# A change to a kernel

A Trainium2 kernel in Tile. Each change is traced through the code before it is run; then its result is given, and at the end why.

## The inputs

From the reference program:

~~~python
D_MODEL = 1024
BATCH = 1
SEQ = 512
DEPTH = 1
MEM_LEN = 256
POOL_WIDTH = D_MODEL // 2
POOL_WINDOWS = (2, 4, 8, 16)
POOL_GROUPS = len(POOL_WINDOWS)
POOL_GROUP_WIDTH = POOL_WIDTH // POOL_GROUPS
DIFF_HEADS = 4
DIFF_HEAD_DIM = 64
DIFF_V_DIM = 2 * DIFF_HEAD_DIM
Q_WIDTH = DIFF_HEADS * 2 * DIFF_HEAD_DIM
ATTN_WIDTH = DIFF_HEADS * DIFF_V_DIM
MIX_WIDTH = POOL_WIDTH + ATTN_WIDTH
IN_PROJ_WIDTH = POOL_WIDTH + 2 * Q_WIDTH + ATTN_WIDTH + MIX_WIDTH
Q_BLOCK = 128
ROPE_THETA = 10000.0
CROSS_HEADS = 4
CROSS_HEAD_DIM = D_MODEL // CROSS_HEADS
D_FF = 4 * D_MODEL
NORM_EPS = 1e-6
NEG_BIG = -1e30
kernel_name = "hybrid_pool_diffattn_gated_block"
_drawn_inputs = setup_inputs
def setup_inputs(seed: int = 0) -> dict:
    key = jax.random.key(seed)
    ks = jax.random.split(key, 24)
    f32 = jnp.float32
    def nrm(k, shape, scale):
        return jax.random.normal(k, shape, f32) * scale
    def gain(k, shape):
        return 1.0 + 0.02 * jax.random.normal(k, shape, f32)
    L = DEPTH
    return {
        "x": jax.random.normal(ks[0], (BATCH, SEQ, D_MODEL), f32),
        "mem": jax.random.normal(ks[1], (BATCH, MEM_LEN, D_MODEL), f32),
        "g_mix": gain(ks[2], (L, D_MODEL)),
        "w_in": nrm(ks[3], (L, D_MODEL, IN_PROJ_WIDTH), D_MODEL ** -0.5),
        "w_pool": nrm(ks[4], (L, POOL_GROUPS, POOL_GROUP_WIDTH, POOL_GROUP_WIDTH), POOL_GROUP_WIDTH ** -0.5),
        "pool_scale": gain(ks[5], (L, POOL_WIDTH)),
        "lambda_q1": nrm(ks[6], (L, DIFF_HEAD_DIM), 0.1),
        "lambda_k1": nrm(ks[7], (L, DIFF_HEAD_DIM), 0.1),
        "lambda_q2": nrm(ks[8], (L, DIFF_HEAD_DIM), 0.1),
        "lambda_k2": nrm(ks[9], (L, DIFF_HEAD_DIM), 0.1),
        "g_subln": gain(ks[10], (L, DIFF_V_DIM)),
        "w_out": nrm(ks[11], (L, MIX_WIDTH, D_MODEL), MIX_WIDTH ** -0.5),
        "g_cross": gain(ks[12], (L, D_MODEL)),
        "g_mem": gain(ks[13], (L, D_MODEL)),
        "w_cq": nrm(ks[14], (L, D_MODEL, D_MODEL), D_MODEL ** -0.5),
        "w_ckv": nrm(ks[15], (L, D_MODEL, 2 * D_MODEL), D_MODEL ** -0.5),
        "w_co": nrm(ks[16], (L, D_MODEL, D_MODEL), D_MODEL ** -0.5),
        "g_mlp": gain(ks[17], (L, D_MODEL)),
        "w_up": nrm(ks[18], (L, D_MODEL, D_FF), D_MODEL ** -0.5),
        "w_down": nrm(ks[19], (L, D_FF, D_MODEL), D_FF ** -0.5),
        "g_final": gain(ks[20], (D_MODEL,)),
    }
def setup_inputs(seed=0):
    import zlib
    import numpy as np
    out = dict(_drawn_inputs(seed))
    spreads = {}
    factors = {'g_mix': 4.334,
     'pool_scale': 8.0,
     'lambda_q1': 6.903,
     'lambda_k2': 8.0,
     'g_subln': 24.222,
     'g_cross': 8.0,
     'g_mem': 8.0,
     'g_mlp': 12.853,
     'g_final': 8.795}
    for name, (base, spread) in spreads.items():
        noise = np.random.default_rng([zlib.crc32(name.encode()), seed]).standard_normal(out[name].shape)
        drawn = base * np.exp(spread * noise) if base else spread * noise
        out[name] = jnp.asarray(drawn.astype(out[name].dtype))
    for name, factor in factors.items():
        out[name] = (out[name] * factor).astype(out[name].dtype)
    return out
~~~

## The kernel

This version passes the check below. Parts that the changes do not touch are left out, as marked.

~~~python
import heapq
import math
from contextlib import ExitStack, nullcontext
import numpy as np
import concourse.bass as bass
import concourse.tile as tile
from concourse import mybir
from concourse._compat import with_exitstack
F32 = mybir.dt.float32
F32R = mybir.dt.float32r
AF = mybir.ActivationFunctionType
ALU = mybir.AluOpType
AX = mybir.AxisListType
P = 128
T = 512
D = 1024
KC = D // P
NT = T // P
M = 256
MT = M // P
FF = 4096
NG = FF // (P * KC)
H = 4
EPS = 1e-6
LAM_INIT = 0.8 - 0.6 * math.exp(-0.3 * 0)
WINDOWS = (2, 4, 8, 16)
PAD = 16
START, SPACE, SOFTMAX, ATTEND, FINISH, POOLING = 20, 6, 15, 3, 6, 23
MEMIN, EARLY, LATE = 16, [4, 5, 6, 0, 1], [2, 7, 3]
WARM = 8
ON_POOL = (1, 3, 5, 7), (1, 3, 5)
STAT1, STATM, TURN = 16, 20, 5
RIGHT_START, RIGHT_SPACE = 12, 10
CO_ORDER = 0, 4, 1, 5, 2, 6, 3, 7
PARTS = "A11", "A12", "A21", "A22"
ORDER = "A11", "A12", "s1", "s2", "s3", "A22", "s4"
CHAIN_ORDER = "A11", "s3", "s2", "A12", "s1", "A22", "s4"
CHAIN_LIST = "A11", "s3", "s1", "s2", "A12", "A22", "s4"
FIRST_ORDER = "A11", "s1", "A12", "s2", "s3", "A22", "s4"
DOWN_ORDER = "A11", "s1", "s2", "A12", "s3", "s4", "A22"
PLAN = "k0 q0 q1 k1 q2 q3 g4 k2 g5 g6 k3 g7 u0 u1 u2 u3 g0 g1 g2 g3"
G_MIX, G_CROSS, G_MEM, G_MLP, PSCALE, GSUB, LAMS = 0, 8, 16, 24, 32, 36, 37
NG_COL = LAMS
NVEC = 4 * 64
COS, SIN, MASK, RCNT = 0, 512, 1024, 1536
NCST = RCNT + 4 * PAD
@with_exitstack
def block_kernel(ctx: ExitStack, tc: tile.TileContext, x0g, xT, memT, wv, wm, wst, wcq, wdn, wckv, wpool, vecs, csts, idn, gfin, out):
    nc = tc.nc
    ctx.enter_context(tc.manual_schedule(engines={mybir.EngineType.PE}))
    pool = ctx.enter_context(tc.tile_pool(name="sb", bufs=1))
    first, early = ExitStack(), ExitStack()
    stage = first.enter_context(tc.tile_pool(name="stage", bufs=1))
    apool = early.enter_context(tc.tile_pool(name="early", bufs=1))
    mid, late = {}, {}
    psum = ctx.enter_context(tc.tile_pool(name="ps", bufs=1, space=bass.MemoryType.PSUM))
    nc.scalar.add_instruction(
        mybir.InstLoadActFuncSet(
            name=nc.get_next_instruction_name(), act_func_set_id=6, ins=[], outs=[],
            engine=mybir.EngineType.Activation,
# ... lines 61 to 63 left out
    def nm(s):
        uid[0] += 1
        return f"{s}_{uid[0]}"
    EARLY_TAGS = ("at", "gate", "padu", "pad", "cst")
    STAGE_TAGS = ("tmp", "ss", "rstd", "rrow", "rscr", "ssm", "mrstd")
    LATE_TAGS = ("tmp", "mraw", "mhl", "sums", "few", "raws")
    MID_TAGS = ("mfac", "mraw")
    def sb(tag, shape, bufs, dt=F32):
        if tag in MID_TAGS and not late:
            return mid["pool"].tile(shape, dt, tag=tag, name=nm(tag), bufs=bufs)
        if tag in STAGE_TAGS and not late:
            return stage.tile(shape, dt, tag=tag, name=nm(tag), bufs=bufs)
        p = apool if tag in EARLY_TAGS else late["pool"] if tag in LATE_TAGS else pool
        return p.tile(shape, dt, tag=tag, name=nm(tag), bufs=bufs)
    def tmp(dt=F32):
        return sb("tmp", [P, T], 3 if late else 10, dt)
    def small(n=1):
        return sb("small", [P, 4], 24)[:, :n]
    def pair(tag, bufs):
        return sb(tag, [P, 2, T], bufs, F32R)
    def ps(tag, bufs):
        return psum.tile([P, T], F32, tag=tag, name=nm(tag), bufs=bufs)
    def acc():
        return ps("acc", 2)
    def f(ap):
        return ap.bitcast(F32)
    V = nc.vector
    G = nc.gpsimd
    WPOOL = ()
    ROPE_E, MERGE_E, MLO_E, ZLO_E = G, G, G, G
    S = nc.scalar
    def mm3(o, lh, ll, rh, rl, start, stop, free=False):
        nc.tensor.matmul(o, lh, rh, start=start, stop=False, skip_group_check=free)
        nc.tensor.matmul(o, lh, rl, start=False, stop=False, skip_group_check=free)
        nc.tensor.matmul(o, ll, rh, start=False, stop=stop, skip_group_check=free)
    def split(hi, lo, src, eng=V):
        S.copy(hi, src)
        eng.tensor_tensor(lo, src, f(hi), op=ALU.subtract)
    home = sb("vx", [P, 608], 1)
    vx = home[:, :NG_COL + T]
    vec = vx[:, :NG_COL]
    cst = sb("cst", [P, NCST], 1)
    FIRST = NG_COL + M
    nc.sync.dma_start(vx[:, :FIRST], x0g[:, :FIRST])
    cos_r = cst[:, COS:COS + T]
    sin_r = cst[:, SIN:SIN + T]
    mask = cst[:, MASK:MASK + T]
    ident = sb("ident", [P, P], 1)
    idle = tmp(mybir.dt.bfloat16)
    V.memset(idle, 0.0)
    warm = ps("acc", 2)
    for j in range(WARM):
        nc.tensor.matmul(warm, idle[:, :P], idle, start=j == 0, stop=j == WARM - 1)
    eps = home[:, 560:561]
    V.memset(eps, EPS)
    one_f = sb("onef", [P, P], 1)
    V.memset(one_f, 1.0)
    ones = sb("ones", [P, P], 1, F32R)
    V.tensor_copy(ones, one_f)
    blocks = []
    def add(src):
        blocks.append(src)
        return len(blocks) - 1
    raw, ready, made = {}, {}, set()
    def fetch(key, src, tag, bufs):
        if key not in raw:
            raw[key] = sb(tag, [P, D], bufs)
            nc.sync.dma_start(raw[key], src)
        return raw[key]
    def part(key, name):
        n = PARTS.index(name)
        if key[0] == "dn":
            return wdn[KC * key[1] + 2 * n + key[3]]
        return (wcq if key[0] == "cq" else wst)[4 * key[1] + n]
    def sibling(key, name):
        return key[:2] + (name,) + key[3:]
    def load(i):
        if i >= len(blocks):
            return
        key = blocks[i]
        if isinstance(key, tuple):
            name, n = key[2], 3 if key[0] == "cq" else 5
            if name in ("s1", "s3"):
                first, then = ("A22", "A21") if name == "s1" else ("A21", "A11")
                if key not in raw:
                    r = fetch(key, part(key, first), "mraw", n)
                    nc.gpsimd.dma_start(r, part(key, then), accum_op=ALU.add)
            elif name in PARTS:
                fetch(key, part(key, name), "mraw" if name == "A11" else "wraw", n if name == "A11" else 3)
        elif i < 2 and i not in raw:
            r = raw[i] = sb("wraw", [P, D], 3)
            nc.sync.dma_start(r[:, :T], blocks[i][:, :T])
            if i == 0:
                nc.sync.dma_start(vx[:, FIRST:], x0g[:, FIRST:])
            load_x(2 * i + 1)
            nc.sync.dma_start(r[:, T:], blocks[i][:, T:])
        else:
            fetch(i, blocks[i], "wraw", 3)
    def combined(key):
        if key[2] in ("s2", "s4"):
            r = raw[sibling(key, "s1")]
            if key[0] != "dn" or key[2] == "s2":
                V.tensor_tensor(r, r, raw[sibling(key, "A11" if key[2] == "s2" else "A12")], op=ALU.add)
            return r
        return raw[key]
    def prep(i):
        if i >= len(blocks) or i in made:
            return
        made.add(i)
        load(i)
        r = combined(blocks[i]) if isinstance(blocks[i], tuple) else raw[i]
        if i >= FIRST_UP and (i - FIRST_UP + 4) % 5 > 2:
            hi = sb("mhl", [P, D], 4, F32R)
            lo = sb("mhl", [P, D], 4, F32R)
        else:
            hi = sb("whi", [P, D], 3, F32R)
            lo = sb("wlo", [P, D], 3, F32R)
        if i == 0:
            V.tensor_copy(hi[:, :T], r[:, :T])
            V.tensor_tensor(lo[:, :T], r[:, :T], f(hi[:, :T]), op=ALU.subtract)
            split(hi[:, T:], lo[:, T:], r[:, T:])
        elif i == 1:
            for c in (slice(T), slice(T, D)):
                split(hi[:, c], lo[:, c], r[:, c])
        else:
            split(hi, lo, r, G if i in WPOOL else V)
        if isinstance(blocks[i], tuple) and blocks[i][0] == "dn" and blocks[i][2] == "s2":
            nc.gpsimd.dma_start(r, part(blocks[i], "A12"), accum_op=ALU.add)
        ready[i] = (hi, lo)
    def weights(i):
        far = 4 if i >= FIRST_UP else 0
        for j in range(i, i + 4 + far):
            if j < FIRST_CQ or (mid if j < FIRST_UP else late):
                load(j)
        for j in range(i, i + 3 + far // 4):
            if j < FIRST_CQ or (mid if j < FIRST_UP else late):
                prep(j)
        return ready.pop(i)
    def rsqrt(dst, ssum, scale, v, l, by=None):
        V.tensor_scalar(v, ssum, scale, EPS, op0=ALU.mult, op1=ALU.add)
        S.activation(l, ssum, AF.Ln, bias=eps, scale=scale)
        S.activation(dst, l, AF.Exp, scale=-0.5)
        S.activation(l, dst, AF.Square)
        V.scalar_tensor_tensor(l, l, -0.5, v, op0=ALU.mult, op1=ALU.mult)
        if by is not None:
            by(dst)
        V.scalar_tensor_tensor(dst, l, 1.5, dst, op0=ALU.add, op1=ALU.mult)
    def split_sq(sq, w, eng=V):
        hi = tmp(F32R)[:, :w]
        lo = tmp(F32R)[:, :w]
        split(hi, lo, sq, eng)
        return hi, lo
    def bcast_sum(o, hi, lo):
        nc.tensor.matmul(o, ones, hi, start=True, stop=False)
        nc.tensor.matmul(o, ones, lo, start=False, stop=True)
    def rstd_full(sp, scratch, w=T):
        o = ps("tr", 2)[:, :w]
        bcast_sum(o, *sp)
        r = sb("rstd", [P, w], 1) if w == T else sb("mrstd", [P, w], 1)[:, :w]
        rsqrt(r, o, 1.0 / D, scratch, tmp()[:, :w])
        return r
    def rstd_rows(sp, n):
        hi, lo = sp
        o = ps("tr", 2)
        for i in range(n):
            c = slice(i * P, (i + 1) * P)
            nc.tensor.matmul(o[:, 2 * i:2 * i + 2], hi[:, c], ones[:, :2], start=True, stop=False)
            nc.tensor.matmul(o[:, 2 * i:2 * i + 2], lo[:, c], ones[:, :2], start=False, stop=True)
        r = sb("rrow", [P, 16], 2)[:, :2 * n]
        rsqrt(r, o[:, :2 * n], 1.0 / D, sb("rscr", [P, 8], 4)[:, :2 * n], sb("rscr", [P, 8], 4)[:, :2 * n])
        return r
    def accumulate(ss, k, src, w=T):
        if k == 0:
            S.activation(ss, src, AF.Square)
        else:
            sq = tmp()[:, :w]
            S.activation(sq, src, AF.Square)
            V.tensor_tensor(ss, ss, sq, op=ALU.add)
    def scaled(hi, lo, src, g):
        S.activation(hi, src, AF.Copy, scale=g)
        V.scalar_tensor_tensor(lo, src, g, f(hi), op0=ALU.mult, op1=ALU.subtract)
    clock = [0]
    due = []
    def after(steps, fn, *args):
        heapq.heappush(due, (clock[0] + steps, uid[0], fn, args))
        uid[0] += 1
    def run_due():
        while due and due[0][0] <= clock[0]:
            _, _, fn, args = heapq.heappop(due)
            fn(*args)
    def tick(n=1):
        for _ in range(n):
            clock[0] += 1
            run_due()
    def flush():
        while due:
            clock[0] = max(clock[0], due[0][0])
            run_due()
    def tile_mm(o, w, rhs, ks=range(KC), first=True, last=True):
        ks = list(ks)
        for n, k in enumerate(ks):
            c = slice(k * P, (k + 1) * P)
            mm3(o, w[0][:, c], w[1][:, c], rhs[k][0], rhs[k][1],
                first and n == 0, last and n == len(ks) - 1)
            tick()
    WU, WQ, WK, WGATE, WOUT, WCO = 0, 4, 8, 12, 20, 28
    base = {"u": WU, "q": WQ, "k": WK, "g": WGATE}
    plan = [(e[0], int(e[1])) for e in
            PLAN.split()]
    where = {}
    for k in range(4):
        where["v", k] = add(wv[k])
    for kind, m in plan:
        where[kind, m] = add(wm[base[kind] + m])
    for m in range(KC):
        where["out", m] = add(wm[WOUT + m])
    for m in range(KC):
        where["mk", m] = add(wckv[m])
    for half in range(2):
        for k in range(4):
            where["mv", half, k] = add(wckv[KC + 4 * half + k])
    FIRST_CQ = len(blocks)
    for n in range(2):
# ... lines 287 to 290 left out
    FIRST_UP = len(blocks)
# ... lines 292 to 298 left out
    def W(*key):
        return weights(where[key])
# ... lines 301 to 303 left out
    st = {}
    def load_x(k):
        xr[k] = tmp()
        nc.sync.dma_start(xr[k], xT[:, k, :])
    def x_in(k):
        pr = pair("xg", 8)
        for c in (slice(M), slice(M, T)) if k == 0 else (slice(T),):
            scaled(pr[:, 0, c], pr[:, 1, c], xr[k][:, c], vec[:, G_MIX + k:G_MIX + k + 1])
        xg[k] = (pr[:, 0, :], pr[:, 1, :])
# ... lines 313 to 328 left out
        lam, lsum, gsub = few[:, :4], few[:, 4:8], few[:, 8:9]
# ... lines 330 to 338 left out
    def v_proj():
        o = [ps("sc", 3), ps("sc", 3), ps("sc", 3), ps("av", 1)]
        tbs = [slice(i * P, (i + 1) * P) for i in range(NT)]
        for b in range(4):
            wh, wl = W("v", b)
            for kk in range(2):
                k = 2 * b + kk
                if k not in xg:
                    x_in(k)
                c = slice(kk * T, (kk + 1) * T)
                for some in (range(2), range(2, NT)) if k == 0 else (range(NT),):
                    for i in some:
                        nc.tensor.matmul(o[i], xg[k][0][:, tbs[i]], wh[:, c], start=k == 0, stop=False)
                    for i in some:
                        nc.tensor.matmul(o[i], xg[k][1][:, tbs[i]], wh[:, c], start=False, stop=False)
                    for i in some:
                        nc.tensor.matmul(o[i], xg[k][0][:, tbs[i]], wl[:, c], start=False, stop=k == KC - 1)
                accumulate(ss, k, xr[k])
        sp = split_sq(ss, T)
        def stats():
            r = rstd_full(sp, ss)
            st["rstd"] = r
            rr = rstd_rows(sp, NT)
            V.tensor_tensor(cos_r, cos_r, r, op=ALU.mult)
            V.tensor_tensor(sin_r, sin_r, r, op=ALU.mult)
            vs = []
            for i in range(NT):
                vh = sb("vr", [P, T], 8, F32R)
                vl = sb("vr", [P, T], 8, F32R)
                scaled(vh, vl, o[i], rr[:, 2 * i:2 * i + 1])
                vs.append((vh, vl))
            st["v"] = vs
            lambdas()
        after(3, stats)
    def qk_proj(which, h):
        o = acc()
        tile_mm(o, W(which, h), xg)
        a, b = tmp(), tmp()
        for j in range(4):
            S.copy(b[32 * (j ^ 1):32 * (j ^ 1) + 32, :], o[32 * j:32 * j + 32, :])
        V.tensor_tensor(a, o, cos_r, op=ALU.mult)
        ROPE_E.tensor_tensor(b, b, sin_r, op=ALU.mult)
        nc.gpsimd.tensor_tensor(a, a, b, op=ALU.add)
        s = pair("s", 6)
        top, bot = slice(0, 64), slice(64, 128)
        S.copy(s[top, 0, :], a[top, :])
        V.tensor_tensor(s[bot, 0, :], a[top, :], f(s[top, 0, :]), op=ALU.subtract)
        S.copy(s[bot, 1, :], a[bot, :])
        V.tensor_tensor(s[top, 1, :], a[bot, :], f(s[bot, 1, :]), op=ALU.subtract)
        st[which, h] = s
        if which == "k":
            z = pair("s", 6)
            nc.sync.dma_start(f(z[top, :, :]), f(s[bot, :, :]))
            nc.sync.dma_start(f(z[bot, :, :]), f(s[top, :, :]))
            st["z", h] = z
    def scores(h, i):
        q, k, z = st["q", h], st["k", h], st["z", h]
        n = P * (i + 1)
        tb = slice(i * P, (i + 1) * P)
        es, sm = [], small(2)
        for c in range(2):
            o = ps("sc", 3)
            nc.tensor.matmul(o[:, :n], q[:, c, tb], k[:, c, :n], start=True, stop=False)
            nc.tensor.matmul(o[:, :n], q[:, c, tb], z[:, c, :n], start=False, stop=True)
            e, mn = tmp(), small()
            with tc.high_priority():
                V.tensor_tensor_reduce(e[:, :n], o[:, :n], mask[:, T - n:], -0.125, 3.0e38,
                                       ALU.add, ALU.min, mn)
                S.activation(e[:, :n], e[:, :n], AF.Exp, bias=mn, scale=-1.0, accum_out=sm[:, c:c + 1])
            es.append(e)
        V.reciprocal(sm, sm)
        V.tensor_tensor(sm[:, 1:2], sm[:, 1:2], st["lam"], op=ALU.mult)
        S.activation(es[1][:, :n], es[1][:, :n], AF.Copy, scale=sm[:, 1:2])
        V.scalar_tensor_tensor(es[0][:, :n], es[0][:, :n], sm[:, 0:1], es[1][:, :n],
                               op0=ALU.mult, op1=ALU.subtract)
        after(SOFTMAX, flip, h, i, es[0])
    def flip(h, i, a):
        if i == 0:
            st["at", h] = (sb("at", [P, NT, T], 2, F32R), sb("at", [P, NT, T], 2, F32R))
        at = st["at", h]
        n = P * (i + 1)
        tr = ps("tr", 2)
        for b in range(i + 1):
            nc.tensor.transpose(tr[:, b * P:(b + 1) * P], a[:, b * P:(b + 1) * P], ident)
        src = tr[:, :n].rearrange("p (b t) -> p b t", t=P)
        split(at[0][:, :i + 1, i * P:(i + 1) * P], at[1][:, :i + 1, i * P:(i + 1) * P], src)
        if i == NT - 1:
            after(ATTEND, attend, h)
    def attend(h):
        at = st["at", h]
        o = ps("av", 1)
        e = slice(h * P, (h + 1) * P)
        for b in range(NT):
            vh, vl = st["v"][b]
            mm3(o[:, b * P:], vh[:, e], vl[:, e], at[0][:, b, b * P:], at[1][:, b, b * P:],
                b == 0, b == NT - 1)
        sq = tmp()
        S.activation(sq, o, AF.Square)
        sp = split_sq(sq, T)
        def finish():
            s = ps("tr", 2)
            bcast_sum(s, *sp)
            y = tmp()
            rsqrt(y, s, 1.0 / P, sq, tmp(),
                  lambda r: V.scalar_tensor_tensor(r, o, st["gsub"], r, op0=ALU.mult, op1=ALU.mult))
            merge(4 + h, y)
        after(FINISH, finish)
    gate, mixed, pooled = {}, {}, {}
    def gate_proj(m):
        o = acc()
        tile_mm(o, W("g", m), xg)
        g = sb("gate", [P, T], 3)
        V.tensor_tensor(g, o, st["rstd"], op=ALU.mult)
        t = tmp()
        S.activation(t, g, AF.Abs)
        S.activation(t, t, AF.Exp, scale=-1.0)
        S.activation(t, t, AF.Ln, bias=one_f[:, 0:1])
        V.scalar_tensor_tensor(g, g, 0.0, t, op0=ALU.min, op1=ALU.subtract)
        S.activation(g, g, AF.Exp)
        gate[m] = g
        if m in pooled:
            merge(m, pooled[m])
    def merge(m, y):
        eng = MERGE_E if m < 4 else V
        eng.tensor_tensor(y, y, gate.pop(m), op=ALU.mult)
        pr = pair("mix", 8)
        split(pr[:, 0, :], pr[:, 1, :], y, MLO_E if m < 4 else V)
        mixed[m] = (pr[:, 0, :], pr[:, 1, :])
    def pool_weights():
        r = sb("wraw", [P, D], 3)[:, :T]
        nc.sync.dma_start(r, wpool)
        p = pair("s", 6)
        split(p[:, 0, :], p[:, 1, :], r)
        st["wp"] = p
    def u_proj(g):
        if g == 0:
            pool_weights()
        w = WINDOWS[g]
        o = acc()
        tile_mm(o, W("u", g), xg)
        u = sb("padu", [P, PAD + T], 2)
        V.memset(u[:, :PAD], 0.0)
        V.tensor_tensor(u[:, PAD:], o, st["rstd"], op=ALU.mult)
        cur, step = u, 1
        while step < w:
            nxt = sb("pad", [P, PAD + T], 2)
            V.memset(nxt[:, :PAD], 0.0)
            nc.gpsimd.tensor_tensor(nxt[:, PAD:], cur[:, PAD:], cur[:, PAD - step:PAD + T - step], op=ALU.add)
            cur, step = nxt, 2 * step
        z = tmp()
        V.scalar_tensor_tensor(z[:, PAD:], cur[:, 2 * PAD:], 1.0 / w, u[:, 2 * PAD:],
                               op0=ALU.mult, op1=ALU.subtract)
        V.tensor_tensor(z[:, :PAD], cur[:, PAD:2 * PAD], cst[:, RCNT + PAD * g:RCNT + PAD * (g + 1)], op=ALU.mult)
        V.tensor_tensor(z[:, :PAD], z[:, :PAD], u[:, PAD:2 * PAD], op=ALU.subtract)
        sp = split_sq(z, T, ZLO_E)
        after(POOLING, pool_mix, g, sp)
    def pool_mix(g, sp):
        y = ps("tr", 2)
        c = slice(g * P, (g + 1) * P)
        mm3(y, st["wp"][:, 0, c], st["wp"][:, 1, c], sp[0], sp[1], True, True)
        if g % 2 == 0:
            st["pooled"] = sb("s", [P, 2, T], 6)
        t = st["pooled"][:, g % 2, :]
        S.activation(t, y, AF.Copy, scale=vec[:, PSCALE + g:PSCALE + g + 1])
        pooled[g] = t
        if g in gate:
            merge(g, t)
    v_proj()
    tiles = {"q": lambda m: qk_proj("q", m), "k": lambda m: qk_proj("k", m), "g": gate_proj, "u": u_proj}
    for n, (kind, m) in enumerate(plan):
        if n == 2:
            for j in range(H * NT):
                after(START + SPACE * j, scores, j // NT, j % NT)
        tiles[kind](m)
    res = {}
    def residual(m, o):
        t = res[m]
        V.tensor_tensor(t, o, t, op=ALU.add)
    def projection(key, rhs, early, late, done, between=None, order=range(KC)):
        held = []
        for m in order[:3]:
            w = W(key, m)
            o = ps("sc", 3)
            tile_mm(o, w, rhs, early, True, False)
            held.append((o, w))
        if between:
            between()
        for m, (o, w) in zip(order, held):
            tile_mm(o, w, rhs, late, False, True)
            done(m, o)
        for m in order[3:]:
# ... lines 530 to 532 left out
    def mem_in():
        mg = {}
        sm = sb("ssm", [P, M], 1)
        for k2 in range(KC // 2):
            t = st["mem"][k2 // 2][:, k2 % 2 * T:(k2 % 2 + 1) * T]
            pr = pair("s", 6)
            for kk in range(2):
                k = 2 * k2 + kk
# ... lines 541 to 545 left out
        sp = split_sq(sm, M)
        def stats():
            st["mrstd"] = rstd_full(sp, sm, M)
            st["mrow"] = rstd_rows(sp, MT)
        after(STATM, stats)
    def mem_k(m):
        o = acc()[:, :M]
        tile_mm(o, W("mk", m), st["mg"])
        t = tmp()[:, :M]
        V.tensor_tensor(t, o, st["mrstd"], op=ALU.mult)
        if m % 2 == 0:
            st["mkp"] = pair("mix", 8)
        p, c = st["mkp"], slice((m % 2) * M, (m % 2 + 1) * M)
        split(p[:, 0, c], p[:, 1, c], t)
        st["mk", m] = (p[:, 0, c], p[:, 1, c])
# ... lines 561 to 576 left out
    A, B = slice(0, M), slice(M, T)
    class Right(dict):
        def __init__(self, col, tag, bufs, tag2, bufs2):
            super().__init__((n, {}) for n in ("B11", "T1", "B21", "B22", "T2", "T3", "T4"))
            self.col, self.pair, self.pair2 = col, (tag, bufs), (tag2, bufs2)
            self.kept, self.both, self.half, self.rest = {}, {}, None, []
        def parts(self, name, k, pr, c):
            self[name][k] = (pr[:, 0, c], pr[:, 1, c])
        def gain(self, m):
            return vec[:, self.col + m:self.col + m + 1]
        def add(self, m):
            k, t, g = m % 4, res[m], self.gain(m)
            pr = pair(*self.pair)
            if late:
                if m < 4:
                    self.both[k] = sb("raws", [P, 2, T], 4)
                x = self.both[k][:, 0, :] if m < 4 else tmp()
            else:
                x = tmp()
            if m < 4:
                S.activation(x, t, AF.Copy, scale=g)
                V.tensor_tensor(x[:, B], x[:, A], x[:, B], op=ALU.subtract)
                self.kept[k] = x[:, B]
                split(pr[:, 0, :], pr[:, 1, :], x)
                self.parts("B11", k, pr, A)
                self.parts("T1", k, pr, B)
                return
            S.activation(x, t, AF.Copy, scale=g)
            b12 = (self.both[k][:, 0, :] if late else tmp())[:, :M]
            S.activation(b12, res[k][:, B], AF.Copy, scale=self.gain(k))
            y = self.both[k][:, 1, :] if late else tmp()
            V.scalar_tensor_tensor(y[:, A], x[:, B], -1.0, self.kept[k], op0=ALU.mult, op1=ALU.subtract)
            V.tensor_tensor(y[:, B], x[:, B], b12, op=ALU.subtract)
            p2 = pair(*self.pair2)
            split(p2[:, 0, :], p2[:, 1, :], y)
            self.parts("T2", k, p2, A)
            self.parts("T3", k, p2, B)
            self.parts("B21", k, pr, A)
            self.parts("B22", k, pr, B)
            if m < KC - 1:
                self.finish(k, x, y, pr)
            else:
                self.rest.append((k, x, y, pr))
        def finish(self, k, x, y, pr):
            split(pr[:, 0, :], pr[:, 1, :], x)
            V.scalar_tensor_tensor(y[:, A], y[:, A], -1.0, x[:, A], op0=ALU.mult, op1=ALU.subtract)
            if k % 2 == 0:
                self.half = pair(*self.pair2)
            c = slice(k % 2 * M, k % 2 * M + M)
            split(self.half[:, 0, c], self.half[:, 1, c], y[:, A])
            self.parts("T4", k, self.half, c)
        def last(self):
            for r in self.rest:
                self.finish(*r)
    ss1 = sb("ss", [P, T], 1)
    rcross = Right(G_CROSS, "xg", 8, "mfac", 6)
    def done_out(m, o):
        residual(m, o)
        accumulate(ss1, m, res[m])
    middle = ExitStack()
    def settle():
        flush()
        sb("edge", [P, 48], 1)
        early.close()
        mid["pool"] = middle.enter_context(tc.tile_pool(name="mid", bufs=1))
        for m in range(KC):
            res[m] = sb("vr", [P, T], 8)
            nc.sync.dma_start(res[m], xT[:, m, :])
        st["mem"] = [sb("mraw", [P, D], 3) for _ in range(2)]
        for j, t in enumerate(st["mem"]):
            nc.sync.dma_start(t, memT[:, 4 * j:4 * j + 4, :])
        after(MEMIN, mem_in)
    projection("out", mixed, EARLY, LATE, done_out, settle)
    sp1 = split_sq(ss1, T)
    def stats1():
        r = rstd_rows(sp1, NT)
        st["r1"] = [r[:, 2 * i:2 * i + 1] for i in range(NT)]
        V.tensor_scalar(r, r, 1.0 / 16.0, None, op0=ALU.mult)
    after(STAT1, stats1)
    cross_o = {}
    def cross_scores(h, tag, bufs):
        es = []
        for j in range(NT // 2):
            o = ps(tag, bufs)
            for b in range(2):
                i = 2 * j + b
                tb = slice(i * P, (i + 1) * P)
                for c in range(2):
                    q, k = st["cq", 2 * h + c], st["mk", 2 * h + c]
                    mm3(o[:, b * M:(b + 1) * M], q[0][:, tb], q[1][:, tb], k[0], k[1], c == 0, c == 1)
            mx, sm = small(2), small(2)
            V.tensor_reduce(mx, o.rearrange("p (b m) -> p b m", b=2), axis=AX.X, op=ALU.max, negate=True)
            e = tmp()
            for b in range(2):
# ... lines 671 to 682 left out
            tr = ps("tr", 2)
# ... lines 684 to 708 left out
    mem_v(1)
    def seven(key, n, order, factors, finish, bank={}, homes={}):
        u, five = dict(homes), None
        def plus(new, o, old):
            if new not in u:
                u[new] = tmp()
            V.tensor_tensor(u[new], o, u[old], op=ALU.add)
# ... lines 716 to 744 left out
    def two(t):
        return t.rearrange("p (j t) -> p j t", j=2)
    RIGHT = {"A11": "B11", "s2": "T2", "s1": "T1", "s3": "T3", "A12": "B21", "A22": "T4", "s4": "B22"}
    def block_product(w, rhs, o, onto=False):
        for i in range(2):
            for k in range(4):
                e = slice((4 * i + k) * P, (4 * i + k + 1) * P)
                mm3(o[:, i * M:(i + 1) * M], w[0][:, e], w[1][:, e], *rhs[k],
                    not onto and i == 0 and k == 0, i == 1 and k == 3, True)
                if k % 2:
                    tick()
    def quads(tag, bufs, store, j0):
        x, y = ((pair(tag, bufs), pair(tag, bufs)) for _ in range(2))
        for i in range(2):
            store(j0 + i, (x[0][:, i, :], x[1][:, i, :]))
            store(j0 + 2 + i, (y[0][:, i, :], y[1][:, i, :]))
        return {c: (q[0][:, :, h], q[1][:, :, h])
                for c, q, h in (("11", x, A), ("12", x, B), ("21", y, A), ("22", y, B))}
    def cross_query(n):
        def store(m, p):
            st["cq", m] = p
        q = quads("s", 6, store, 4 * n)
        def finish(c, t, sign):
            hi, lo = q[c]
            t = two(t)
            if sign > 0:
                split(hi, lo, t)
            else:
                S.activation(hi, t, AF.Copy, scale=sign)
                V.scalar_tensor_tensor(lo, t, sign, f(hi), op0=ALU.mult, op1=ALU.subtract)
# ... lines 775 to 791 left out
    def done_co(m, o):
        with tc.high_priority() if m in CO_ORDER[-2:] else nullcontext():
            residual(m, o)
            right.add(m)
        if m == KC - 1:
            right.last()
    def renew():
        flush()
        middle.close()
        first.close()
        late["pool"] = ctx.enter_context(tc.tile_pool(name="late", bufs=1))
# ... lines 803 to 805 left out
    def square_sum(t, i, col):
        S.activation(tmp(), rows[t, i], AF.Square, accum_out=sums[:, col:col + 1])
    def turn(i, t):
        o = ps("tr", 2) if t % 2 else acc()
# ... lines 810 to 823 left out
    def gather(t, i, o, c=slice(T), minus=False):
        y, o, n = rows[t, i][:, c], o[:, c], (6 if minus else 2) * NT + t
        V.scalar_tensor_tensor(y, o, sums[:, n:n + 1], y, op0=ALU.mult, op1=ALU.add)
    gf = []
    few = {}
    def begin_norm(t, c):
        few[t] = sb("few", [P, 8], 4)
        V.tensor_scalar(few[t][:, 0:1], c, 1.0 / D, EPS, op0=ALU.mult, op1=ALU.add)
    def norm(t, c, by):
        x, v, l, r = (few[t][:, j:j + 1] for j in range(4))
        V.scalar_tensor_tensor(v, c, by, x, op0=ALU.mult, op1=ALU.add)
        S.activation(l, v, AF.Ln)
        S.activation(r, l, AF.Exp, scale=-0.5)
    def refine(t):
        _, v, l, r = (few[t][:, j:j + 1] for j in range(4))
        V.tensor_tensor(l, r, r, op=ALU.mult)
        V.scalar_tensor_tensor(l, l, -0.5, v, op0=ALU.mult, op1=ALU.mult)
        V.scalar_tensor_tensor(r, l, 1.5, r, op0=ALU.add, op1=ALU.mult)
    def scale(t, i, y, eng, queue=nc.sync):
        r = few[t][:, 3:4]
        if eng is S:
            S.activation(y, y, AF.Copy, scale=r)
        else:
            V.tensor_scalar(y, y, r, None, op0=ALU.mult)
        queue.dma_start(out[t * P:(t + 1) * P, i * T:(i + 1) * T], y)
    def chained(key, n, factors, finish, u, seven):
        x, y, w = ps("sc", 3), own[n % 2], ps("sc", 3)
        for name in CHAIN_ORDER:
# ... lines 852 to 869 left out
    def up_set(n, done):
        one, both = sb("raws", [P, 2, T], 4), sb("raws", [P, 2, T], 4)
        home = {"11": one[:, 0, :], "21": one[:, 1, :], "12": both[:, 0, :], "22": both[:, 1, :]}
        def finish(c, t, sign):
            S.activation(home[c], t, AF.Relu, scale=sign)
            S.activation(home[c], home[c], AF.Square)
            if c == "21":
                done("1", one)
            elif c == "12":
                done("2", both)
# ... lines 880 to 888 left out
    def flat(t):
        return t.rearrange("p a t -> p (a t)")
    def factor(fac, name, t):
        hi, lo = (flat(pair("xg", 8)) for _ in range(2))
        split(hi, lo, flat(t))
        fac[name] = hi, lo
    def down_part(o, f, t, b, wt, first, h=slice(0, T)):
        for kk in range(2):
            e = slice(kk * T + h.start, kk * T + h.stop)
            c = slice((2 * b + kk) * M + t * P, (2 * b + kk) * M + (t + 1) * P)
            mm3(o[:, h], f[0][:, c], f[1][:, c], wt[0][:, e], wt[1][:, e], first and b + kk == 0, b + kk == 2, True)
        if h.start == 0:
            tick()
    ADDS = {"s1": ("22",), "s2": ("12",), "A12": ("11",), "s3": ("22",), "s4": ("12",), "A22": ("21",)}
    def begin(t, i):
        begin_norm(t, col(3 * NT + 2 * t + i))
    def early_step(t, i):
        square_sum(t, i, 3 * NT + 2 * t + i)
        if not i:
            begin(t, i)
        G.tensor_tensor(rows[t, i], rows[t, i], gf[0][:, i * T:(i + 1) * T], op=ALU.mult)
    def col(n):
        return sums[:, n:n + 1]
    def onto(t, c, o, to):
        V.scalar_tensor_tensor(to[:, c], rows[t, 1][:, c], col(NT + t), o[:, c], op0=ALU.mult, op1=ALU.add)
    def finale(fac, z, apart):
        f4, fl = fac[RIGHT["s4"]], fac[RIGHT["A22"]]
        junk = sb("mraw", [P, D], 5)
        g0, g1 = gf[0][:, :T], gf[0][:, T:]
        byd = 1.0 / D
        def squares(src, c, n):
            S.activation(junk[:, c], src, AF.Square, accum_out=col(n))
        def product(z_, name, f, t, o, ws, cs):
            for b in range(2):
                if len(ws) == b:
                    ws.append(W("dn", NG - 1, name, b))
            for c in cs:
                for b in range(2):
                    down_part(o, f, t, b, ws[b], z_, c)
# ... lines 928 to 971 left out
        x, z = ([ps(tag, n) for _ in range(2)] for tag, n in (("tr", 2), ("sc", 3)))
# ... lines 973 to 984 left out
                apart = ps("tr", 2)
# ... lines 986 to 1010 left out
    for g in range(NG):
        fac, raws = {}, {}
        def even(c, t):
            raws["1" + c] = t
            if c == "1":
                factor(fac, "B11", t)
            else:
                V.tensor_tensor(raws["11"], raws["11"], t, op=ALU.subtract)
                factor(fac, "T1", raws["11"])
        def odd(c, t):
            raws["2" + c] = t
            if c == "1":
                factor(fac, "B21", t)
            else:
                with tc.high_priority():
                    V.scalar_tensor_tensor(raws["11"], t, -1.0, raws["11"], op0=ALU.mult, op1=ALU.subtract)
                    factor(fac, "T2", raws["11"])
        up_set(2 * g, even)
        up_set(2 * g + 1, odd)
        if g == NG - 1:
            gf.append(flat(sb("mix", [P, 2, T], 8)))
            nc.sync.dma_start(gf[0], gfin)
        down(g, fac, raws)
    flush()
def _mtiles(w):
    k, n = w.shape
    return w.reshape(k // P, P, n // P, P).transpose(2, 1, 0, 3).reshape(n // P, P, k)
def _ntiles(w):
    k, n = w.shape
    return (w.reshape(k // (2 * P), 2, P, n // T, T).transpose(3, 0, 2, 1, 4)
            .reshape(-1, P, 2 * T))
def _constants():
    c = np.zeros((P, NCST), np.float32)
    e = -np.arange(0, 64, 2, dtype=np.float32) / np.float32(64)
    inv = (10000.0 ** e.astype(np.float64)).astype(np.float32)
    ang = np.arange(T, dtype=np.float32)[:, None] * inv[None, :]
    cos, sin = np.cos(ang).T, np.sin(ang).T
    for j in range(4):
        c[32 * j:32 * j + 32, COS:COS + T] = cos
        c[32 * j:32 * j + 32, SIN:SIN + T] = sin if j % 2 else -sin
    q, k = np.arange(P)[:, None], np.arange(P)[None, :]
    c[:, MASK + T - P:MASK + T] = np.where(k > q, np.float32(-1e30), np.float32(0))
    for g, w in enumerate(WINDOWS):
        cnt = np.minimum(np.arange(PAD) + 1, w).astype(np.float32)
        c[:, RCNT + PAD * g:RCNT + PAD * (g + 1)] = np.float32(1) / cnt
    return c
def _layout(i):
    w_in = i["w_in"][0]
    col = lambda a: a.reshape(-1, P).T
    wm = np.concatenate(
        [_mtiles(w_in[:, :1536]), _mtiles(w_in[:, 2048:]), _mtiles(i["w_out"][0]),
         _mtiles(i["w_co"][0])])
    wst = (i["w_up"][0].reshape(2, 4, P, NG, 2, 2, 2, P).transpose(3, 4, 5, 0, 2, 6, 1, 7)
           .reshape(NG * 8, P, D))
    wcq = (i["w_cq"][0].reshape(2, 4, P, 2, 2, 2, P).transpose(3, 4, 0, 2, 5, 1, 6)
           .reshape(8, P, D))
    wdn = (i["w_down"][0].reshape(NG, 4, 2, P, 2, T).transpose(0, 4, 1, 3, 2, 5)
           .reshape(NG * KC, P, D))
    wckv = np.concatenate([_mtiles(i["w_ckv"][0][:, :D]), _ntiles(i["w_ckv"][0][:, D:])])
    lams = np.concatenate([i[n][0] for n in ("lambda_q1", "lambda_k1", "lambda_q2", "lambda_k2")])
    xT = i["x"][0].reshape(T, KC, P).transpose(2, 1, 0)
    gains = [col(i[n]) for n in ("g_mix", "g_cross", "g_mem", "g_mlp", "pool_scale", "g_subln")]
    return {
        "x0g": np.concatenate(gains + [xT[:, 0, :]], axis=1),
        "xT": xT,
        "memT": i["mem"][0].reshape(M, KC, P).transpose(2, 1, 0),
        "wv": _ntiles(w_in[:, 1536:2048]),
        "wm": wm,
        "wst": wst,
        "wcq": wcq,
        "wdn": wdn,
        "wckv": wckv,
        "wpool": i["w_pool"][0].transpose(1, 0, 2).reshape(P, T),
        "vecs": np.broadcast_to(lams, (P, NVEC)),
        "csts": _constants(),
        "idn": np.eye(P, dtype=np.float32),
        "gfin": np.broadcast_to(i["g_final"], (P, D)),
    }
def kernel(**inputs):
# ... lines 1090 to 1094 left out
    args = [nc.dram_tensor(n, a.shape, mybir.dt.from_np(a.dtype), kind="ExternalInput").ap()
            for n, a in arrays.items()]
    args.append(nc.dram_tensor("out", (T, D), F32, kind="ExternalOutput").ap())
# ... lines 1098 to 1102 left out
~~~

## The check

Each version is built for the chip and then run in the instruction-level simulator with its race detector on. The run must end, and the outputs must be finite and agree with the reference within bounds. A version can fail by a data race, a semaphore race, a deadlock, NaN or inf, wrong values, a read of memory that it has not written, or a refusal by the build. The simulator fills memory that was never written with NaN and refuses most reads of bytes that still belong to an earlier tile. Tile gives a tile its slot at its first write; tiles of one tag take their slots in the order in which the code first writes them, while other ready work may be reordered; a deadlock over slots is found when the kernel is built. The race detector takes semaphore waits and drains, with what follows from them, as order. Queue order serves between TensorE's matmuls and transposes, except in the row-tile case below; on another engine it does not order a compute instruction's write after an earlier compute instruction's read, whatever the distance. It also counts as data races, when nothing orders them, two engines on one PSUM bank and 32-partition quadrant, reads included; two matmuls from different row tiles of one tiling mode into one bank and quadrant; and two Pool instructions in which different Q7 cores both read or both write the same 16 partitions, the cores being counted from each operand's start partition. A wait on an engine's compute instruction covers its earlier compute instructions. Most reads of SBUF or PSUM bytes last written under another tensor's name are refused, padding included.

## Change 1, to the kernel above

~~~diff
--- before.py
+++ after.py
@@ -26,6 +26,7 @@
 WINDOWS = (2, 4, 8, 16)
 PAD = 16
 START, SPACE, SOFTMAX, ATTEND, FINISH, POOLING = 20, 6, 15, 3, 6, 23
+PREP, ROTATED, SUMMED = 2, 7, 2
 MEMIN, EARLY, LATE = 16, [4, 5, 6, 0, 1], [2, 7, 3]
 WARM = 8
 ON_POOL = (1, 3, 5, 7), (1, 3, 5)
@@ -90,7 +91,7 @@
     V = nc.vector
     G = nc.gpsimd
     WPOOL = ()
-    ROPE_E, MERGE_E, MLO_E, ZLO_E = G, G, G, G
+    MERGE_E, MLO_E, ZLO_E = G, G, G
     S = nc.scalar
     def mm3(o, lh, ll, rh, rl, start, stop, free=False):
         nc.tensor.matmul(o, lh, rh, start=start, stop=False, skip_group_check=free)
@@ -98,6 +99,10 @@
         nc.tensor.matmul(o, ll, rh, start=False, stop=stop, skip_group_check=free)
     def split(hi, lo, src, eng=V):
         S.copy(hi, src)
+        eng.tensor_tensor(lo, src, f(hi), op=ALU.subtract)
+    def parts_of(hi, lo, src, wait, eng=V):
+        S.copy(hi, src)
+        yield wait
         eng.tensor_tensor(lo, src, f(hi), op=ALU.subtract)
     home = sb("vx", [P, 608], 1)
     vx = home[:, :NG_COL + T]
@@ -185,6 +190,8 @@
         elif i == 1:
             for c in (slice(T), slice(T, D)):
                 split(hi[:, c], lo[:, c], r[:, c])
+        elif 4 <= i < 4 + len(plan):
+            chain(parts_of(hi, lo, r, PREP))
         else:
             split(hi, lo, r, G if i in WPOOL else V)
         if isinstance(blocks[i], tuple) and blocks[i][0] == "dn" and blocks[i][2] == "s2":
@@ -251,6 +258,10 @@
         while due and due[0][0] <= clock[0]:
             _, _, fn, args = heapq.heappop(due)
             fn(*args)
+    def chain(steps):
+        n = next(steps, None)
+        if n is not None:
+            after(n, chain, steps)
     def tick(n=1):
         for _ in range(n):
             clock[0] += 1
@@ -373,19 +384,22 @@
     def qk_proj(which, h):
         o = acc()
         tile_mm(o, W(which, h), xg)
+        chain(rotate(which, h, o))
+    def rotate(which, h, o):
         a, b = tmp(), tmp()
-        for j in range(4):
-            S.copy(b[32 * (j ^ 1):32 * (j ^ 1) + 32, :], o[32 * j:32 * j + 32, :])
+        V.tensor_tensor(b, o, sin_r, op=ALU.mult)
         V.tensor_tensor(a, o, cos_r, op=ALU.mult)
-        ROPE_E.tensor_tensor(b, b, sin_r, op=ALU.mult)
-        nc.gpsimd.tensor_tensor(a, a, b, op=ALU.add)
+        for j in range(2):
+            nc.gpsimd.dma_start(a[j::2, :], b[1 - j::2, :], accum_op=ALU.add)
+        yield ROTATED
         s = pair("s", 6)
+        st[which, h] = s
         top, bot = slice(0, 64), slice(64, 128)
         S.copy(s[top, 0, :], a[top, :])
+        S.copy(s[bot, 1, :], a[bot, :])
+        yield 1
         V.tensor_tensor(s[bot, 0, :], a[top, :], f(s[top, 0, :]), op=ALU.subtract)
-        S.copy(s[bot, 1, :], a[bot, :])
         V.tensor_tensor(s[top, 1, :], a[bot, :], f(s[bot, 1, :]), op=ALU.subtract)
-        st[which, h] = s
         if which == "k":
             z = pair("s", 6)
             nc.sync.dma_start(f(z[top, :, :]), f(s[bot, :, :]))
@@ -395,35 +409,39 @@
         q, k, z = st["q", h], st["k", h], st["z", h]
         n = P * (i + 1)
         tb = slice(i * P, (i + 1) * P)
-        es, sm = [], small(2)
+        es, mn, sm = [], [], small(2)
         for c in range(2):
             o = ps("sc", 3)
             nc.tensor.matmul(o[:, :n], q[:, c, tb], k[:, c, :n], start=True, stop=False)
             nc.tensor.matmul(o[:, :n], q[:, c, tb], z[:, c, :n], start=False, stop=True)
-            e, mn = tmp(), small()
-            with tc.high_priority():
-                V.tensor_tensor_reduce(e[:, :n], o[:, :n], mask[:, T - n:], -0.125, 3.0e38,
-                                       ALU.add, ALU.min, mn)
-                S.activation(e[:, :n], e[:, :n], AF.Exp, bias=mn, scale=-1.0, accum_out=sm[:, c:c + 1])
-            es.append(e)
+            es.append(tmp()[:, :n])
+            mn.append(small())
+            V.tensor_tensor_reduce(es[c], o[:, :n], mask[:, T - n:], -0.125, 3.0e38, ALU.add, ALU.min, mn[c])
+        yield 1
+        for c in range(2):
+            S.activation(es[c], es[c], AF.Exp, bias=mn[c], scale=-1.0, accum_out=sm[:, c:c + 1])
+        yield SUMMED
         V.reciprocal(sm, sm)
         V.tensor_tensor(sm[:, 1:2], sm[:, 1:2], st["lam"], op=ALU.mult)
-        S.activation(es[1][:, :n], es[1][:, :n], AF.Copy, scale=sm[:, 1:2])
-        V.scalar_tensor_tensor(es[0][:, :n], es[0][:, :n], sm[:, 0:1], es[1][:, :n],
-                               op0=ALU.mult, op1=ALU.subtract)
-        after(SOFTMAX, flip, h, i, es[0])
-    def flip(h, i, a):
+        yield 1
+        S.activation(es[1], es[1], AF.Copy, scale=sm[:, 1:2])
+        yield 1
+        V.scalar_tensor_tensor(es[0], es[0], sm[:, 0:1], es[1], op0=ALU.mult, op1=ALU.subtract)
+        yield SOFTMAX - SUMMED - 3
         if i == 0:
             st["at", h] = (sb("at", [P, NT, T], 2, F32R), sb("at", [P, NT, T], 2, F32R))
         at = st["at", h]
-        n = P * (i + 1)
         tr = ps("tr", 2)
         for b in range(i + 1):
-            nc.tensor.transpose(tr[:, b * P:(b + 1) * P], a[:, b * P:(b + 1) * P], ident)
+            nc.tensor.transpose(tr[:, b * P:(b + 1) * P], es[0][:, b * P:(b + 1) * P], ident)
         src = tr[:, :n].rearrange("p (b t) -> p b t", t=P)
-        split(at[0][:, :i + 1, i * P:(i + 1) * P], at[1][:, :i + 1, i * P:(i + 1) * P], src)
+        hi, lo = (x[:, :i + 1, i * P:(i + 1) * P] for x in at)
+        S.copy(hi, src)
+        yield 1
+        V.tensor_tensor(lo, src, f(hi), op=ALU.subtract)
         if i == NT - 1:
-            after(ATTEND, attend, h)
+            yield ATTEND - 1
+            yield from attend(h)
     def attend(h):
         at = st["at", h]
         o = ps("av", 1)
@@ -432,50 +450,70 @@
             vh, vl = st["v"][b]
             mm3(o[:, b * P:], vh[:, e], vl[:, e], at[0][:, b, b * P:], at[1][:, b, b * P:],
                 b == 0, b == NT - 1)
-        sq = tmp()
+        sq, hi, lo = tmp(), tmp(F32R), tmp(F32R)
         S.activation(sq, o, AF.Square)
-        sp = split_sq(sq, T)
-        def finish():
-            s = ps("tr", 2)
-            bcast_sum(s, *sp)
-            y = tmp()
-            rsqrt(y, s, 1.0 / P, sq, tmp(),
-                  lambda r: V.scalar_tensor_tensor(r, o, st["gsub"], r, op0=ALU.mult, op1=ALU.mult))
-            merge(4 + h, y)
-        after(FINISH, finish)
+        S.copy(hi, sq)
+        yield 2
+        V.tensor_tensor(lo, sq, f(hi), op=ALU.subtract)
+        yield FINISH - 2
+        s = ps("tr", 2)
+        bcast_sum(s, hi, lo)
+        y, l = tmp(), tmp()
+        V.tensor_scalar(sq, s, 1.0 / P, EPS, op0=ALU.mult, op1=ALU.add)
+        S.activation(l, s, AF.Ln, bias=eps, scale=1.0 / P)
+        S.activation(y, l, AF.Exp, scale=-0.5)
+        S.activation(l, y, AF.Square)
+        yield 2
+        V.scalar_tensor_tensor(l, l, -0.5, sq, op0=ALU.mult, op1=ALU.mult)
+        V.scalar_tensor_tensor(y, o, st["gsub"], y, op0=ALU.mult, op1=ALU.mult)
+        V.scalar_tensor_tensor(y, l, 1.5, y, op0=ALU.add, op1=ALU.mult)
+        yield 1
+        yield from merge(4 + h, y)
     gate, mixed, pooled = {}, {}, {}
     def gate_proj(m):
         o = acc()
         tile_mm(o, W("g", m), xg)
-        g = sb("gate", [P, T], 3)
+        chain(gating(m, o))
+    def gating(m, o):
+        g, t = sb("gate", [P, T], 3), tmp()
         V.tensor_tensor(g, o, st["rstd"], op=ALU.mult)
-        t = tmp()
+        yield 1
         S.activation(t, g, AF.Abs)
         S.activation(t, t, AF.Exp, scale=-1.0)
         S.activation(t, t, AF.Ln, bias=one_f[:, 0:1])
+        yield 2
         V.scalar_tensor_tensor(g, g, 0.0, t, op0=ALU.min, op1=ALU.subtract)
+        yield 1
         S.activation(g, g, AF.Exp)
         gate[m] = g
         if m in pooled:
-            merge(m, pooled[m])
+            yield 1
+            yield from merge(m, pooled[m])
     def merge(m, y):
         eng = MERGE_E if m < 4 else V
         eng.tensor_tensor(y, y, gate.pop(m), op=ALU.mult)
+        yield 2 if m < 4 else 1
         pr = pair("mix", 8)
-        split(pr[:, 0, :], pr[:, 1, :], y, MLO_E if m < 4 else V)
-        mixed[m] = (pr[:, 0, :], pr[:, 1, :])
+        hi, lo = pr[:, 0, :], pr[:, 1, :]
+        S.copy(hi, y)
+        yield 1
+        (MLO_E if m < 4 else V).tensor_tensor(lo, y, f(hi), op=ALU.subtract)
+        mixed[m] = (hi, lo)
     def pool_weights():
         r = sb("wraw", [P, D], 3)[:, :T]
         nc.sync.dma_start(r, wpool)
         p = pair("s", 6)
-        split(p[:, 0, :], p[:, 1, :], r)
         st["wp"] = p
+        yield 5
+        yield from parts_of(p[:, 0, :], p[:, 1, :], r, 1)
     def u_proj(g):
         if g == 0:
-            pool_weights()
-        w = WINDOWS[g]
+            chain(pool_weights())
         o = acc()
         tile_mm(o, W("u", g), xg)
+        chain(pooling(g, o))
+    def pooling(g, o):
+        w = WINDOWS[g]
         u = sb("padu", [P, PAD + T], 2)
         V.memset(u[:, :PAD], 0.0)
         V.tensor_tensor(u[:, PAD:], o, st["rstd"], op=ALU.mult)
@@ -485,30 +523,38 @@
             V.memset(nxt[:, :PAD], 0.0)
             nc.gpsimd.tensor_tensor(nxt[:, PAD:], cur[:, PAD:], cur[:, PAD - step:PAD + T - step], op=ALU.add)
             cur, step = nxt, 2 * step
+            yield 2
         z = tmp()
         V.scalar_tensor_tensor(z[:, PAD:], cur[:, 2 * PAD:], 1.0 / w, u[:, 2 * PAD:],
                                op0=ALU.mult, op1=ALU.subtract)
         V.tensor_tensor(z[:, :PAD], cur[:, PAD:2 * PAD], cst[:, RCNT + PAD * g:RCNT + PAD * (g + 1)], op=ALU.mult)
         V.tensor_tensor(z[:, :PAD], z[:, :PAD], u[:, PAD:2 * PAD], op=ALU.subtract)
-        sp = split_sq(z, T, ZLO_E)
-        after(POOLING, pool_mix, g, sp)
-    def pool_mix(g, sp):
+        yield 1
+        hi, lo = tmp(F32R), tmp(F32R)
+        S.copy(hi, z)
+        yield 1
+        ZLO_E.tensor_tensor(lo, z, f(hi), op=ALU.subtract)
+        yield POOLING - 2 - 2 * (g + 1)
         y = ps("tr", 2)
         c = slice(g * P, (g + 1) * P)
-        mm3(y, st["wp"][:, 0, c], st["wp"][:, 1, c], sp[0], sp[1], True, True)
+        mm3(y, st["wp"][:, 0, c], st["wp"][:, 1, c], hi, lo, True, True)
         if g % 2 == 0:
             st["pooled"] = sb("s", [P, 2, T], 6)
         t = st["pooled"][:, g % 2, :]
         S.activation(t, y, AF.Copy, scale=vec[:, PSCALE + g:PSCALE + g + 1])
         pooled[g] = t
         if g in gate:
-            merge(g, t)
+            yield 1
+            yield from merge(g, t)
     v_proj()
+    e = mybir.EngineType
+    ordered = ExitStack()
+    ordered.enter_context(tc.manual_schedule(engines={e.PE, e.DVE, e.Activation, e.Pool}))
     tiles = {"q": lambda m: qk_proj("q", m), "k": lambda m: qk_proj("k", m), "g": gate_proj, "u": u_proj}
     for n, (kind, m) in enumerate(plan):
         if n == 2:
             for j in range(H * NT):
-                after(START + SPACE * j, scores, j // NT, j % NT)
+                after(START + SPACE * j, lambda j: chain(scores(j // NT, j % NT)), j)
         tiles[kind](m)
     res = {}
     def residual(m, o):
@@ -636,6 +682,7 @@
     middle = ExitStack()
     def settle():
         flush()
+        ordered.close()
         sb("edge", [P, 48], 1)
         early.close()
         mid["pool"] = middle.enter_context(tc.tile_pool(name="mid", bufs=1))
@@ -1045,9 +1092,9 @@
     inv = (10000.0 ** e.astype(np.float64)).astype(np.float32)
     ang = np.arange(T, dtype=np.float32)[:, None] * inv[None, :]
     cos, sin = np.cos(ang).T, np.sin(ang).T
-    for j in range(4):
-        c[32 * j:32 * j + 32, COS:COS + T] = cos
-        c[32 * j:32 * j + 32, SIN:SIN + T] = sin if j % 2 else -sin
+    for j in range(2):
+        c[j::2, COS:COS + T] = np.tile(cos, (2, 1))
+        c[j::2, SIN:SIN + T] = np.tile(-sin if j else sin, (2, 1))
     q, k = np.arange(P)[:, None], np.arange(P)[None, :]
     c[:, MASK + T - P:MASK + T] = np.where(k > q, np.float32(-1e30), np.float32(0))
     for g, w in enumerate(WINDOWS):
@@ -1057,8 +1104,9 @@
 def _layout(i):
     w_in = i["w_in"][0]
     col = lambda a: a.reshape(-1, P).T
+    qk = w_in[:, 512:1536].reshape(D, 16, 2, 32).swapaxes(2, 3).reshape(D, 1024)
     wm = np.concatenate(
-        [_mtiles(w_in[:, :1536]), _mtiles(w_in[:, 2048:]), _mtiles(i["w_out"][0]),
+        [_mtiles(w_in[:, :512]), _mtiles(qk), _mtiles(w_in[:, 2048:]), _mtiles(i["w_out"][0]),
          _mtiles(i["w_co"][0])])
     wst = (i["w_up"][0].reshape(2, 4, P, NG, 2, 2, 2, P).transpose(3, 4, 5, 0, 2, 6, 1, 7)
            .reshape(NG * 8, P, D))
~~~

### Trace

1. The hunks in order.
- New constants `PREP, ROTATED, SUMMED = 2, 7, 2`; `ROPE_E` removed.
- `parts_of`: `split` with a yield between the `hi` and `lo` writes.
- `prep`: blocks 4..23 use `chain(parts_of(...))`; tags `whi`, `wlo`, `wraw` (3 slots each).
- `chain`: runs a generator to its next yield, reschedules through `after`.
- `rotate`: RoPE by two accumulating GpSimd DMAs, `a[j::2, :]` from `b[1 - j::2, :]`; tags `tmp`, `s`, bank `acc`.
- `scores`, `attend`, `gating`, `merge`, `pool_weights`, `pooling`: same instructions, spread over ticks; tags `tmp` (10), `s` (6), `gate` (3), `at` (2), `tr`, `sc`, `av`.
- `manual_schedule` extended to DVE, Activation and Pool from the plan loop to `settle`.
- `_constants` and `_layout`: q/k columns and cos/sin rows interleaved.

2. Is the new RoPE arithmetic right? The reshape `(D, 16, 2, 32).swapaxes(2, 3)` puts old column `g*64 + s*32 + d` at `g*64 + 2d + s`. Partition p holds half `p % 2`, frequency `(p % 64) // 2`. `c[j::2]` row r gets `tile(cos)[r]`, frequency `r % 32`; p = 66 gives r = 33, frequency 1, and (66 % 64)//2 = 1. Even rows hold +sin, odd rows -sin. j = 0: a[even] = x1·cos + b[odd] = x1·cos − x2·sin. j = 1: a[odd] = x2·cos + x1·sin. The old code gave `-sin` to the first half after the swap: the same result. q and k share the permutation and `top`/`bot` remain whole 64-groups, so the scores agree.

3. Is the operand `a[j::2, :]` legal? It is an SBUF tile `[128, 512]` whose dim 0 steps two partitions, count 64, used by a DMA only. The Trainium skill, "SBUF — State Buffer", demands a one-row step in dim 0 for compute engines and refers DMAs elsewhere. The Trainium skill, "DMA: Bandwidth & Descriptors", states that the DGE takes partitions from dim 0, warns of partition steps in later dims, and puts accumulate on GpSimd. Here the step lies in dim 0 and the issuer is `nc.gpsimd`. Each destination element is named once. On a DMA partition step of 2 the Trainium skill does not say; a refusal stays possible, unproven. The two accumulates write disjoint partitions of `a` and only read `b`; both follow the DVE writes through the tile history of `a` and `b`.

4. The clock. `v_proj` has no tick, so plan entry n spans ticks 8n+1..8n+8: k0 ends at 8, q0 16, q1 24, k1 32, q2 40, q3 48, g4 56, k2 64, g5 72, g6 80, k3 88, g7 96, u0..u3 104..128, g0..g3 136..160. `scores` j starts at 16 + 20 + 6j = 36 + 6j.

5. Is `lo` of a weight written before its read? `weights(i)` preps up to i+2, so block i+2 gets `lo` 2 ticks into block i and is read 16 ticks later. Blocks 4 and 5 are prepped in `v_proj` at clock 0, with `lo` due at tick 2. Block 4 is k0: `tile_mm` issues `mm3` for k = 0 at clock 0, and its third matmul reads `ll`, i.e. `w[1][:, 0:128]`, before any `tick()`. Tracing exactly: `W("v", 2)` calls `weights(2)`, range(2, 5), so `prep(4)` runs; `4 <= 4 < 24` holds; `chain` issues `S.copy(hi, src)`, receives 2, and calls `after(2, chain, steps)`, due at clock 0 + 2 = 2.

6. Does the clock move between that `prep(4)` and k0? The `v_proj` loop contains matmuls, `x_in`, `accumulate`; none of the printed bodies calls `tick` or `flush`. It ends with `after(3, stats)`. Then `qk_proj("k", 0)` runs `W("k", 0)` = `weights(4)`, where `prep(4)` returns early (`i in made`) and `ready.pop(4)` hands out `(hi, lo)`. In `tile_mm`: n = 0, `mm3`, then `tick()` to clock 1; n = 1, `mm3`, then `tick()` to clock 2, where the `lo` subtract is finally traced. So `nc.tensor.matmul(o, ll, rh, ...)` for k = 0 (columns 0..127) and k = 1 (columns 128..255) read the `wlo` tile of block 4 before its only write. The index is confirmed by `where`: four `add(wv[k])` give 0..3, and `PLAN` begins with `k0`, index 4. The old `split(hi, lo, r, ...)` wrote `lo` inside `prep`. Lines 301-303 and 313-328 are left out; the printed definitions give no tick on this path.

7. What follows from that read? Tile gives a slot at the first write, and this tile has had none when the two matmuls are traced. No read-after-write edge can exist; the later subtract is ordered after those readers instead. Either the build refuses a read of a tile without a slot, or the matmul reads bytes never written under this name: the `wlo` tag rotates over 3 slots, already filled by blocks 0..3, so the bytes belong to an earlier tile and the simulator refuses the read. Both are a read of unwritten memory at root, on every schedule. Block 5 (q0), prepped at clock 0 too, gets `lo` at tick 2 and is read from clock 8: in order.

8. Python lookups. `scores(0, 0)` at 36 needs `z0` (8 + 7 + 1 = 16). Head 1 at 60: `z1` at 40. Head 2 at 84: `z2` at 72. Head 3 at 108: `z3` at 96. `merge(4+h)`: j = 3 starts at 54, transposes at 69, `attend` at 72, merge at 81; `gate[4]` set at 60. Heads 1..3 merge at 105, 129, 153 against gates at 76, 84, 100. At most three gates are live before 81: g4, g5, g6 (allocated at 80), then g7 at 96 after g4 leaves. `st["wp"]` is written at 101-102, read at 104 + 23 = 127. For g = 3 the last yield is 23 − 2 − 8 = 13, positive.

9. Slots under code-ordered engines. `tmp`: a score holds two tiles, one for 5 ticks and one for 15, every 6 ticks, about 4 live; `rotate` 2, of which `a` for 8 ticks; `attend` up to 3; `gating` 1; `pooling` `hi`/`lo` pairs live up to 127, 135, 143, 151. Near tick 122: scores 4, attend 3, pooling 2+2 plus `z` could touch 10 or more, so a slot deadlock at build is possible; the old code also held the pooling pairs for 23 ticks but let DVE and Activation reorder. This count is not exact enough for a finding. `tr` is held one extra tick per transpose, with 2 slots and uses 6 ticks apart.

10. Weighing. The arithmetic closes (step 2). The partition-stepped DMA and the `tmp` pressure are possible faults only. The certain fault is step 6: the deferred `lo` write of block 4 is traced after two matmuls that read it, at the very first plan entry. A build refusal could report it first, but the expected outcome is a read of memory not written under that tile.

Verdict before the run: it reads memory that it has not written, or goes out of bounds (chance of passing: 5 in 100).

### Result

The version deadlocked.

~~~text
DeadlockException: Deadlock detected!
Tile wraw_668_1937 (needed by I-1938, InstDMACopy from kernel.py::136) is waiting for a slot of tag 'wraw' of pool 'sb' (bufs=3); all of that tag's slots are held by wraw_635_1798, wraw_643_1826, wraw_649_1851.
Tile whi_644_1828 (needed by I-1830, InstTensorCopy from kernel.py::101) is waiting for a slot of tag 'whi' of pool 'sb' (bufs=3); all of that tag's slots are held by whi_600_1692, whi_620_1753, whi_636_1800.
Tile mraw_831_2716 (needed by I-2717, InstDMACopy from kernel.py::136) is waiting for a slot of tag 'mraw' of pool 'mid' (bufs=3); all of that tag's slots are held by mraw_662_1895, mraw_663_1896, mraw_825_2675.
If the tiles on a line above must be live at the same time, raise bufs= for their tag or give some of them another tag.
  line 1146, in kernel: with tile.TileContext(nc, schedule_with_timeline_sim=True) as tc:
~~~

## Trying a fix

The message has `whi_644`, needed by the copy at line 101, that is `split`, waiting on `whi_600`, `whi_620`, `whi_636`. Counting blocks, these three are `out` blocks 24, 25, 26, which `projection` keeps in `held` for its `late` pass; `whi_644` is block 27, prepped by `weights(25)`. Its copy precedes `flush()` on Activation, which the change put in code order. The `late` matmuls need a copy of `mixed` traced after it: a cycle. `wraw_635` is block 27's unread source, so `wraw_668`, block 30, waits too; the `mraw` line follows. Preps from block 27 on can come after `settle`; `mid` marks that without more SBUF. Separately, step 6 holds: block 4's `lo` is traced after two readers, so it goes back to `split`.

~~~diff
--- before.py
+++ after.py
@@ -191,5 +191,5 @@
             for c in (slice(T), slice(T, D)):
                 split(hi[:, c], lo[:, c], r[:, c])
-        elif 4 <= i < 4 + len(plan):
+        elif 4 < i < 4 + len(plan):
             chain(parts_of(hi, lo, r, PREP))
         else:
@@ -204,5 +204,5 @@
                 load(j)
         for j in range(i, i + 3 + far // 4):
-            if j < FIRST_CQ or (mid if j < FIRST_UP else late):
+            if j < where["out", 3] or (mid if j < FIRST_UP else late):
                 prep(j)
         return ready.pop(i)
~~~

Before `settle` only blocks up to 26 are prepped, each `whi` slot then coming from a block whose matmuls are already traced. `weights(27)` preps 27, 28 and 29 after the `late` matmuls, with Activation free to reorder; block 30's load merely waits for 27's split. No tile is added. Block 4's `lo` now precedes its readers. Left are faults that the deadlock hid: the stepped accumulating DMA, or a race between queues. Chance of passing: 77 in 100.

The patched version passed the check.

The run confirms the patch as a whole, in the simulator and not on a chip; neither hunk was tested alone. It cures the fault: the `late` matmuls, after which the three held blocks release their `whi` slots, are traced before block 27 is split. It gives up the early prep of blocks 27 and 28 and block 4's spacing by `PREP`. `settle`, after `ordered.close()`, might be another place for those preps.

## Why change 1 failed

The rule: a tile waits until its tag has a free slot, so where the waiting engine is held to code order, the release must not depend on later work of that engine. In the earlier kernel only PE was ordered in this stretch, and Activation could run that work first. The Trainium skill, "PSUM — Partial Sum Buffer", states that the ScalarE queue is strict FIFO. For block 4 the rule is that a write must be traced before its readers, as the old `split` inside `prep` did.

On a chip. The build stops while the instructions are being ordered, so no program exists and nothing reaches a chip.

The trace in hindsight. Step 9, "Slots under code-ordered engines", counted only `tmp` and `tr`. No step counted `whi` or followed the clock past 160, although step 1 noted ordering "from the plan loop to `settle`". The printed `held.append((o, w))` over `order[:3]`, the look-ahead `range(i, i + 3 + far // 4)` and `sb("whi", [P, D], 3, F32R)` give five live tiles.

The early read of block 4's `lo` (steps 5 to 7) is correctly traced, but its outcome was not run alone. The patched version lacks it, because `4 < i` sends block 4 to `split`. Step 5's "16 ticks later" counts from `prep`; the first read comes 14 ticks after `lo`. Step 10 ranked the read first, yet a slot deadlock is found at build, before any simulated read. Step 9's "uses 6 ticks apart" omits the `tr` tiles of `attend` and `pooling`.

To carry over. When a change puts more engines under `manual_schedule`, count the live tiles of every tag written up to the closing line, prefetched tiles included. For a first write that must wait for a slot, check whether the release depends on an instruction traced later on the same engine.
